# A change to a kernel

A Trainium2 kernel in raw Bass. Each change is traced through the code before it is run; then its result is given, and at the end why.

## The inputs

From the reference program:

~~~python
D_MODEL = 1024
BATCH = 1
SEQ = 1024
DEPTH = 2
A_HEADS = 8
A_HEAD_DIM = 64
A_WIDTH = A_HEADS * A_HEAD_DIM
IDX_HEADS = 8
IDX_DIM = 64
TOPK_MAX = 256
Q_BLOCK = 128
REL_BUCKETS = 32
REL_MAX_DIST = 128
B_HEADS = 4
B_KEY_DIM = 64
B_VAL_DIM = 128
B_KEY_WIDTH = B_HEADS * B_KEY_DIM
B_VAL_WIDTH = B_HEADS * B_VAL_DIM
GATE_RANK = 16
GATE_NORMALIZER = 16.0
GLA_CHUNK = 64
LRU_WIDTH = D_MODEL
LRU_BLOCKS = 4
LRU_BLOCK_DIM = LRU_WIDTH // LRU_BLOCKS
CONV_WIDTH = 4
LRU_C = 8.0
EPS = 1e-6
N_EVEN = (DEPTH + 1) // 2
N_ODD = DEPTH // 2
EVEN_SPLIT_SIZES = (
    A_WIDTH, A_WIDTH, A_WIDTH, A_WIDTH,
    IDX_HEADS * IDX_DIM, IDX_DIM, IDX_HEADS,
    B_KEY_WIDTH, B_KEY_WIDTH, B_VAL_WIDTH,
    B_VAL_WIDTH, GATE_RANK,
)
EVEN_IN = sum(EVEN_SPLIT_SIZES)
MIX_WIDTH_EVEN = A_WIDTH + B_VAL_WIDTH
kernel_name = "hybrid_dsa_gla_rglru_sandwich"
_drawn_inputs = setup_inputs
def setup_inputs(seed: int = 0) -> dict:
    key = jax.random.key(seed)
    ks = jax.random.split(key, 20)
    f32 = jnp.float32
    def nrm(k, shape, scale):
        return jax.random.normal(k, shape, f32) * scale
    u = jax.random.uniform(ks[16], (N_ODD, LRU_WIDTH), f32, 0.9, 0.999)
    a0 = u ** (1.0 / LRU_C)
    return {
        'x': nrm(ks[0], (BATCH, SEQ, D_MODEL), 1.0),
        'rel_bias': nrm(ks[1], (REL_BUCKETS, A_HEADS), 0.2),
        'pre_norm': 1.0 + nrm(ks[2], (DEPTH, D_MODEL), 0.05),
        'post_norm': 1.0 + nrm(ks[3], (DEPTH, D_MODEL), 0.05),
        'even_w_in': nrm(ks[4], (N_EVEN, D_MODEL, EVEN_IN), D_MODEL ** -0.5),
        'even_gate_w2': nrm(ks[5], (N_EVEN, GATE_RANK, B_KEY_WIDTH), GATE_RANK ** -0.5),
        'even_gate_b2': nrm(ks[6], (N_EVEN, B_KEY_WIDTH), 0.1),
        'even_w_out': nrm(ks[7], (N_EVEN, MIX_WIDTH_EVEN, D_MODEL), MIX_WIDTH_EVEN ** -0.5),
        'odd_w_in': nrm(ks[8], (N_ODD, D_MODEL, 2 * LRU_WIDTH), D_MODEL ** -0.5),
        'odd_conv_w': nrm(ks[9], (N_ODD, CONV_WIDTH, LRU_WIDTH), CONV_WIDTH ** -0.5),
        'odd_conv_b': nrm(ks[10], (N_ODD, LRU_WIDTH), 0.02),
        'odd_w_a': nrm(ks[11], (N_ODD, LRU_BLOCKS, LRU_BLOCK_DIM, LRU_BLOCK_DIM), LRU_BLOCK_DIM ** -0.5),
        'odd_b_a': nrm(ks[12], (N_ODD, LRU_WIDTH), 0.02),
        'odd_w_x': nrm(ks[13], (N_ODD, LRU_BLOCKS, LRU_BLOCK_DIM, LRU_BLOCK_DIM), LRU_BLOCK_DIM ** -0.5),
        'odd_b_x': nrm(ks[14], (N_ODD, LRU_WIDTH), 0.02),
        'odd_lambda': jnp.log(a0) - jnp.log1p(-a0),
        'odd_w_out': nrm(ks[15], (N_ODD, LRU_WIDTH, D_MODEL), LRU_WIDTH ** -0.5),
    }
def setup_inputs(seed=0):
    import zlib
    import numpy as np
    out = dict(_drawn_inputs(seed))
    spreads = {}
    factors = {'rel_bias': 3.087, 'odd_b_a': 22.387, 'odd_b_x': 8.0}
    for name, (base, spread) in spreads.items():
        noise = np.random.default_rng([zlib.crc32(name.encode()), seed]).standard_normal(out[name].shape)
        drawn = base * np.exp(spread * noise) if base else spread * noise
        out[name] = __import__('jax').numpy.asarray(drawn.astype(out[name].dtype))
    for name, factor in factors.items():
        out[name] = (out[name] * factor).astype(out[name].dtype)
    return out
~~~

## The kernel

This version passes the check below. Parts that the changes do not touch are left out, as marked.

~~~python
from contextlib import ExitStack, contextmanager
from itertools import zip_longest
import numpy as np
import concourse.bass as bass
from concourse import mybir
F32 = mybir.dt.float32
F32R = mybir.dt.float32r
BF16 = mybir.dt.bfloat16
I32 = mybir.dt.int32
ALU = mybir.AluOpType
ACT = mybir.ActivationFunctionType
P = 128
T = 1024
D = 1024
NT = T // P
KD = D // P
HALF = 512
A_HEADS, A_DIM = 8, 64
PAIRS = A_HEADS // 2
TOPK = 256
B_HEADS, B_KEY, B_VAL = 4, 64, 128
CHUNK = 64
NCH = T // CHUNK
RANK = 16
BUCKETS, MAX_DIST = 32, 128
NEAR = 2 * P
LRU_BLOCKS = 4
EPS = 1e-6
LRU_C = 8.0
NEG = -3.0e38
AQ, AK, AV, AG = 0, 512, 1024, 1536
IQ, IK, BQ, BV, BG, BLR = 2048, 2560, 2632, 3144, 3656, 4168
IW_BLR_AT = 96
QBS = list(range(TOPK // P, NT))
GROUPS = ([2, 5, 7], [3, 4, 6])
COL = {qb: n for n, qb in enumerate(GROUPS[0] + GROUPS[1])}
BITS = 31
LOGIT_SCALE = (A_DIM ** -0.5, 1.0)
def pieces(w):
    return (1, w) if w <= HALF else (2, w // 2)
class Tally:
    def __init__(self, sem):
        self.sem, self.n = sem, 0
    def __call__(self, ins, by=1):
        ins.then_inc(self.sem, by)
        self.n = self.n + by
        return ins
@contextmanager
def rounds(eng, count, *per_round):
    bases = [t.n for t, _ in per_round]
    with eng.Fori(0, count) as i:
        for (t, step), base in zip(per_round, bases):
            t.n = base + i * step
        yield i
    for (t, step), base in zip(per_round, bases):
        t.n = base + count * step
def build(nc, x, rel_bias, pre_norm, post_norm, even_w_in, even_gate_w2, gate_b2, even_w_out,
          odd_w_in, odd_channels, odd_w_a, odd_w_x, odd_w_out, near_buckets, out):
    ctx = ExitStack()
    KB = 1024
    BASE = 16512
    R0, R1, R2, R3 = BASE, BASE + 64 * KB, BASE + 128 * KB, BASE + 168 * KB
    R4 = R3 + 39424
    def at(name, shape, dt, offset):
        return nc.alloc_sbuf_tensor_at(name, shape, dt, offset=offset)
    def dram(name, shape):
        return nc.dram_tensor(name, shape, F32).ap()
    def sem(name):
        return ctx.enter_context(nc.semaphore(name))
# ... lines 70 to 106 left out
    def score_of(qb):
        return score[:, sc_off[qb]:sc_off[qb] + (qb + 1) * P]
    def mask_of(qb):
        return score_of(qb) if qb in QBS else low_mask[:, qb * P:(2 * qb + 1) * P]
# ... lines 111 to 114 left out
    SM = R1 + 62 * KB + 256
# ... lines 116 to 190 left out
    ps = ctx.enter_context(nc.psum_tensor("ps", [P, 8, HALF], F32))
# ... lines 192 to 197 left out
    def row(a):
        return bass.AP(tensor=a.tensor, offset=a.offset, ap=[[0, P], [1, D]])
    C_AV, C_BV, C_BQK, C_AG, C_BG, C_PAIR, C_WOE, C_ODD, C_WOO = 4, 8, 12, 16, 20, 24, 32, 40, 56
    BQK_ORDER = (0, 2, 1, 3)
    def dst_slot(c):
        return c % 4 if c < C_BQK else c % 2
    N_IQ = C_AV + 1
    FIRST = [(c, hf) for hf in range(2) for c in range(N_IQ)]
    PRODUCTS = [("first", q) for q in range(2 * N_IQ)] + [("iw",)]
# ... lines 207 to 211 left out
    BY_DVE = ("first", "iw", "pair")
    def nth_product(*key):
        return PRODUCTS.index(key)
    def low_count(*key):
        return sum(k[0] in BY_DVE for k in PRODUCTS[:nth_product(*key) + 1])
    def copy_count(*key):
        return sum(k[0] not in BY_DVE for k in PRODUCTS[:nth_product(*key) + 1])
    def last_product(c):
        if c < C_AV:
            return nth_product("first", FIRST.index((c, 1)))
        if c < C_BQK:
            i, n = divmod(c - C_AV, 4)
            return nth_product(("av", "bv")[i], n // 2, NT - 1)
        if c < C_AG:
            return nth_product("bqk", BQK_ORDER[c - C_BQK], 1)
        if c < C_PAIR:
            return nth_product("g", c, 1)
        return nth_product("pair", (c - C_PAIR) // 2, 2 + c % 2)
    def before_in_slot(c):
        return c - 4 if c < C_BQK else (c - 4 if c < C_BQK + 2 else c - 2)
    def gla_at(t):
        turned = 7 * t // 4 + 1
        return turned, turned + 1, min(turned + 3, 15)
    INDEXED = []
# ... lines 236 to 276 left out
    ys_hi, ys_lo, mix2_full, post2_rms, post2_done, x2_ready = (sem(n) for n in ("ys_hi", "ys_lo", "mix2_full", "post2_rms", "post2_done", "x2_ready"))
    dve_step, act_step, pool_step, pe_step = sem("dve_step"), sem("act_step"), sem("pool_step"), sem("pe_step")
    ODD_SEQ = [(0, 0), (0, 1), (1, 0), (1, 1), (0, 2), (0, 3), (2, 0), (2, 1),
               (1, 2), (1, 3), (3, 0), (3, 1), (2, 2), (2, 3), (3, 2), (3, 3)]
    ODD_HALVES = [(0, 0), (1, 0), (0, 1), (1, 1)] + [(i, hf) for i in range(2, len(ODD_SEQ)) for hf in range(2)]
    ODD_BANK = [0, 1, 6, 7]
    W2_BANK = [2, 4, 0, 6]
    def odd_half(n, m, hf):
        return ODD_HALVES.index((ODD_SEQ.index((n, m)), hf))
    def evictions(i):
        conv = sum(ODD_SEQ[c][1] < 2 for c, hf in ODD_HALVES[:i + 1])
        return conv, i + 1 - conv
    S_BANK = [2, 4]
    IX_BANK = [2, 4, 6]
    TURN_BANK = [1, 6]
    def PAIR_BANK(p, f):
        return 7 if (p, f) == (0, 1) else 0
    def keys(qb):
        return max(NEAR, (qb + 1) * P)
    NW = PAIRS * NT
    STEPS = NW + 1
# ... lines 298 to 309 left out
    NU, NG = len(UNITS), len(TURNS)
    def nth(u):
        p, e, qb = UNITS[u]
        return p * NT + qb
    def turns_at(a):
        return [g for u in units_at[a] for g in turns_of[u]] if 0 <= a < STEPS else []
    def unit_of(n, e):
        return UNITS.index((n // NT, e, n % NT))
    def buffer_of(u):
        p, e, qb = UNITS[u]
        return (nth(u) + e) % 2 * 2 + e
# ... lines 321 to 327 left out
    def filler(a):
        return FILLERS[a] if a < len(FILLERS) else []
# ... lines 330 to 352 left out
        def load_x(t):
            sp.dma_start(xt0[:, t, :], x[0, t * P:(t + 1) * P, :]).then_inc(x_in[t], 16)
# ... lines 355 to 375 left out
        def store_gla(t):
            sp.wait_ge(gla_scaled, t + 1)
            sp.dma_start(gla_d[t * P:(t + 1) * P, :], g_st[:, t % 2, :]).then_inc(gla_out[t % 2], 16)
# ... lines 379 to 388 left out
        def load_near(p):
            for e in range(2):
                if p >= 2:
                    sp.wait_ge(near_ready, UNITS.index((p - 2, e, NT - 1)) + 1)
                sp.dma_start(near[:, p % 2 * 2 + e, :], bass.AP(tensor=bias_d.tensor, offset=(2 * p + e) * P * 3 * P + P - 1,
                                                                ap=[[3 * P - 1, P], [1, NEAR]])).then_inc(near_in[p % 2 * 2 + e], 16)
# ... lines 395 to 432 left out
        def load_gates(n):
            for g, w in enumerate((odd_w_a, odd_w_x)):
                sp.dma_start(gw_raw[:, g, :, :], w[0, n].rearrange("(k p) e -> p k e", p=P)).then_inc(gw_in, 16)
# ... lines 436 to 521 left out
        def scale_gla(t):
            pool.wait_ge(gla_norm, t + 1)
            gn = g_st[:, t % 2, :].rearrange("p (h n) -> p h n", h=B_HEADS)
            rs = grstd[:, t * B_HEADS:(t + 1) * B_HEADS].unsqueeze(2).to_broadcast([P, B_HEADS, B_VAL])
            pool.tensor_tensor(gn, gn, rs, ALU.mult).then_inc(gla_scaled, 1)
# ... lines 527 to 532 left out
        def near_bias(u):
            p, e, qb = UNITS[u]
            w = min(NEAR, (qb + 1) * P)
            pool.wait_ge(near_in[p % 2 * 2 + e], 16 * (p // 2 + 1))
            if e:
                pool.wait_ge(s_masked[0], nth(u) + 1)
            elif p:
                pool.wait_ge(s_masked[1], nth(u) - NT + 1)
            dst = mask_of(qb)[:, (qb + 1) * P - w:]
            pool.tensor_tensor(dst, nearm[:, qb, NEAR - w:NEAR], near[:, p % 2 * 2 + e, NEAR - w:NEAR], ALU.add).then_inc(near_ready, 1)
# ... lines 543 to 567 left out
        def low_gates(n):
            pool.wait_ge(gw_hi, n + 1)
            pool.tensor_tensor(gwL[:, :, :, :], gw_raw[:, :, :, :], gwH[:, :, :, :].bitcast(F32), ALU.subtract).then_inc(gw_lo, 1)
# ... lines 571 to 579 left out
    def _(act):
        def high(c):
# ... lines 582 to 603 left out
            act.activation(wH[:, dst_slot(c), :, :], raw[:, c % 2, :, :], ACT.Copy).then_inc(w_hi, 1)
        steps = Tally(act_step)
        def own(ins):
            steps(ins)
            act.wait_ge(act_step, steps.n)
        def square(t, tile, ss, junk):
            own(act.activation(junk[:, :], tile, ACT.Square, accum_out=ss[:, t:t + 1]))
        def root(t, ss, done):
            act.activation(rms[:, t:t + 1], ss[:, t:t + 1], ACT.Sqrt, bias=epst, scale=1.0 / D).then_inc(done, 1)
# ... lines 613 to 616 left out
        def norm0(t):
            act.wait_ge(x_in[t], 16)
            square(t, xt0[:, t, :], ssq, junk0)
            root(t, ssq, rms_ready)
        def high_h(t):
            act.wait_ge(h_turned, t + 1)
            b = S_BANK[t % 2]
            act.activation(hH[:, :, t * P:(t + 1) * P], ps[:, b:b + 2, :].rearrange("p b (k n) -> p (b k) n", n=P),
                           ACT.Copy).then_inc(hh_done, 1)
        def high_mixed():
            act.wait_ge(mixed_in, 32)
            act.wait_ge(mixed_pad, 2)
            act.activation(mxH[:, :, :], rawm[:, :, :], ACT.Copy).then_inc(mixed_hi, 1)
        def high_first(q):
            c, hf = FIRST[q]
            cols = slice(hf * HALF, (hf + 1) * HALF)
            act.wait_ge(proj_full, q + 1)
            if c < C_AV:
                act.wait_ge(h_ready, c + 1)
                act.activation(iqH[:, c, cols], ps[:, q % 2, :], ACT.Copy).then_inc(proj_high, 1)
            else:
                act.activation(iwblr[0:A_HEADS, cols], ps[64:64 + A_HEADS, q % 2, :], ACT.Copy)
                act.activation(iwblr[IW_BLR_AT:IW_BLR_AT + RANK, cols], ps[IW_BLR_AT:IW_BLR_AT + RANK, q % 2, :], ACT.Copy)
                act.activation(ikH[0:64, cols], ps[0:64, q % 2, :], ACT.Copy).then_inc(proj_high, 1)
# ... lines 641 to 675 left out
        def relus(qb, c):
            banks, w = pieces((qb + 1) * P)
            for e in range(2):
                n = QBS.index(qb) * A_HEADS + 2 * c + e
                act.wait_ge(sc_full, n + 1)
                if n >= 2:
                    act.wait_ge(acc_done, n - 1)
                b = IX_BANK[n % 3]
                act.activation(relu[:, n % 2, 0:banks * w].rearrange("p (b w) -> p b w", b=banks),
                               ps[:, b:b + banks, 0:w], ACT.Relu).then_inc(relu_done, 1)
        def values_out(name, s, t):
            q = nth_product(name, s, t)
            act.wait_ge(proj_full, q + 1)
            dst = v if name == "av" else bv
            act.activation(dst[:, t, s * NEAR:(s + 1) * NEAR], ps[:, q % 2, 0:NEAR], ACT.Copy).then_inc(proj_copied, 1)
# ... lines 691 to 719 left out
        def exponents(pr):
            if pr:
                act.wait_ge(decs_ready, 1)
            act.wait_ge(cum_ready, 2 * pr + 1)
            act.activation(g_a[:, :], g_c[:, :], ACT.Exp, scale=1.0 / 16).then_inc(exp_ready, 1)
            act.activation(g_b[:, :], g_c[:, :], ACT.Exp, scale=-1.0 / 16).then_inc(exp_ready, 1)
            act.wait_ge(cum_ready, 2 * pr + 2)
            act.activation(g_d[:, :], g_d[:, :], ACT.Exp, scale=-1.0 / 16).then_inc(exp_ready, 1)
# ... lines 728 to 735 left out
        def keys_out(t):
            act.wait_ge(kn_full, t + 1)
            if t >= 2:
                act.wait_ge(u_full, 2 * (t - 1))
            act.activation(kn[:, t % 2, :, :], ps[:, 2, 0:2 * P].rearrange("p (a n) -> p a n", a=2), ACT.Copy).then_inc(kn_ready, 1)
        def gla_result(u):
# ... lines 742 to 752 left out
            act.wait_ge(o_out, u + 1)
            four = slice(u * B_HEADS, (u + 1) * B_HEADS)
            act.activation(grms[:, four], gssq[:, four], ACT.Sqrt, bias=epst, scale=1.0 / B_VAL).then_inc(gla_root, 1)
        for i in range(16):
# ... lines 757 to 770 left out
        def split_pair(p, f):
            hf, j = divmod(f, 2)
            act.wait_ge(proj_full, nth_product("pair", p, f) + 1)
            if p >= 2:
                act.wait_ge(s_full[1], NT * (p - 1))
            act.activation(qkH[p % 2][:, j, hf * HALF:(hf + 1) * HALF], ps[:, PAIR_BANK(p, f), :], ACT.Copy,
                           scale=LOGIT_SCALE[j]).then_inc(proj_high, 1)
        def exponent(u):
            p, e, qb = UNITS[u]
            i, w = buffer_of(u), (qb + 1) * P
            act.wait_ge(max_ready[e], nth(u) + 1)
            act.activation(prob[:, i, 0:w], prob[:, i, 0:w], ACT.Exp, bias=nmx[:, i:i + 1],
                           accum_out=lsum[:, i:i + 1]).then_inc(exp_done[e], 1)
        def copy_turned(g):
            m = TURNS[g][2]
            act.wait_ge(turn_full, g + 1)
            if g < 2:
                for t in range(2):
                    act.wait_ge(gla_out[t], 8 * NT)
            else:
                act.wait_ge(pv_done, g - 1)
            act.activation(pT[:, g % 2, 0:m * P], ps[:, TURN_BANK[g % 2], 0:m * P], ACT.Copy).then_inc(turn_out, 1)
# ... lines 793 to 824 left out
        def split_mix(t):
            if t >= 2:
                act.wait_ge(mix_full, t - 1)
            act.activation(msH[:, t % 2, :, :], mixT[:, :, t * P:(t + 1) * P], ACT.Copy).then_inc(ms_hi, 1)
# ... lines 829 to 847 left out
        def xr_of(n, j, hf):
            i = odd_half(n, j, hf)
            act.wait_ge(odd_full, i + 1)
            if n and hf == 0:
                act.wait_ge(conv_done, 2 * (n - 1) + j + 1)
            act.activation(xr[:, j, 3 + hf * HALF:3 + (hf + 1) * HALF], ps[:, ODD_BANK[i % 4], :], ACT.Copy).then_inc(xr_ready, 1)
        def xch_of(n, j):
            if n:
                act.wait_ge(gate_full, 4 * n)
            act.wait_ge(conv_done, 2 * n + j + 1)
            act.activation(xcH[:, j, :], xc[:, j, :], ACT.Copy).then_inc(xch_done, 1)
        def gate_weights(n):
            act.wait_ge(gw_in, 32 * n + 32)
            if n:
                act.wait_ge(gate_full, 4 * n)
            act.activation(gwH[:, :, :, :], gw_raw[:, :, :, :], ACT.Copy).then_inc(gw_hi, 1)
        def silu_of(n, j):
            if n:
                act.wait_ge(y_done, 2 * (n - 1) + j + 1)
            for hf in range(2):
                i = odd_half(n, 2 + j, hf)
                act.wait_ge(odd_full, i + 1)
                act.activation(silu_g[:, j, hf * HALF:(hf + 1) * HALF], ps[:, ODD_BANK[i % 4], :], ACT.Sigmoid).then_inc(sgg_done, 1)
        def sigmoids(n):
            if n:
                act.wait_ge(y_done, 2 * n)
            for j in range(2):
                for g, dst, bias in ((0, t_r, bias_a), (1, t_i, bias_x)):
                    act.wait_ge(gate_full, 4 * n + 2 * j + g + 1)
                    b = S_BANK[g]
                    act.activation(dst[:, j, :].rearrange("p (b w) -> p b w", b=2), ps[:, b:b + 2, :], ACT.Sigmoid,
                                   bias=bias[:, 2 * n + j:2 * n + j + 1]).then_inc(gate_sig, 1)
        def decays(n):
            act.wait_ge(gate_sig, 4 * n + 4)
            for j in range(2):
                J = 2 * n + j
                act.activation(t_a[:, j, :], t_r[:, j, :], ACT.Exp, scale=lam_n[:, J:J + 1])
                act.activation(y[:, J, :], t_r[:, j, :], ACT.Tanh, scale=lam_p[:, J:J + 1]).then_inc(tanh_done, 1)
        def roots(n):
            for j in range(2):
                act.wait_ge(ratio_done, 2 * n + j + 1)
                act.activation(t_r[:, j, :], y[:, 2 * n + j, :], ACT.Sqrt).then_inc(mult_done, 1)
        def split_y(k):
            if k < 2:
                act.wait_ge(conv_done, 2 * LRU_BLOCKS)
            elif k >= 6:
                act.wait_ge(input_gated, 2 * LRU_BLOCKS)
            act.wait_ge(y_done, k + 1)
            act.activation(ysH[k][:, :], y[:, k, :], ACT.Copy).then_inc(ys_hi, 1)
        act.wait_ge(lam_3, 1)
        high(C_ODD + 2)
        for j in range(2):
            xr_of(0, j, 0)
        gate_weights(0)
        for j in range(2):
            xr_of(0, j, 1)
            high(C_ODD + 3 + j)
        for j in range(2):
            xch_of(0, j)
        for n in range(LRU_BLOCKS):
            if n + 1 < LRU_BLOCKS:
                for j in range(2):
                    for hf in range(2):
                        xr_of(n + 1, j, hf)
                    high(C_ODD + ODD_SEQ.index((n + 1, j)) + 3)
            sigmoids(n)
            if n + 1 < LRU_BLOCKS:
                gate_weights(n + 1)
            decays(n)
            if n + 1 < LRU_BLOCKS:
                silu_of(n, 0)
                high(C_ODD + ODD_SEQ.index((n, 2)) + 3)
                for j in range(2):
                    xch_of(n + 1, j)
                roots(n)
                silu_of(n, 1)
                if n + 2 < LRU_BLOCKS:
                    high(C_ODD + ODD_SEQ.index((n, 3)) + 3)
        n = LRU_BLOCKS - 1
        for k in range(2):
            high(C_WOO + k)
            split_y(k)
        split_y(2)
        silu_of(n, 0)
        split_y(3)
        roots(n)
        high(C_WOO + 2)
        split_y(4)
        split_y(5)
        silu_of(n, 1)
        high(C_WOO + 3)
        split_y(6)
        high(C_WOO + 4)
        split_y(7)
        for k in range(5, KD):
            high(C_WOO + k)
        for t in range(NT):
            b = W2_BANK[t % 4]
            act.wait_ge(mix2_full, t + 1)
            own(act.activation(junk3[:, :].rearrange("p (b w) -> p b w", b=2), ps[:, b:b + 2, :], ACT.Square, accum_out=ssq[:, t:t + 1]))
            root(t, ssq, post2_rms)
    @block.vector
    def _(dve):
        steps = Tally(dve_step)
        def own(ins):
            steps(ins)
            dve.wait_ge(dve_step, steps.n)
        def scale_x(t):
            dve.wait_ge(rms_ready, t + 1)
            own(dve.reciprocal(rstd[:, t:t + 1], rms[:, t:t + 1]))
            if t >= 2:
                dve.wait_ge(h_turned, t - 1)
            dve.scalar_tensor_tensor(hn0[:, t % 2, :], xt0[:, t, :], rstd[:, t:t + 1], wpre0[:, :],
                                     ALU.mult, ALU.mult).then_inc(h_ready, 1)
        def low_h(t):
            dve.wait_ge(hh_done, t + 1)
            b = S_BANK[t % 2]
            toks = slice(t * P, (t + 1) * P)
            dve.tensor_tensor(hL[:, :, toks], ps[:, b:b + 2, :].rearrange("p b (k n) -> p (b k) n", n=P),
                              hH[:, :, toks].bitcast(F32), ALU.subtract).then_inc(hl_done, 1)
        def low_first(q):
            c, hf = FIRST[q]
            cols = slice(hf * HALF, (hf + 1) * HALF)
            dve.wait_ge(proj_high, q + 1)
            if c < C_AV:
                dve.wait_ge(h_ready, c + 5)
                dve.tensor_tensor(iqL[:, c, cols], ps[:, q % 2, :], iqH[:, c, cols].bitcast(F32), ALU.subtract).then_inc(proj_free, 1)
            else:
                dve.tensor_tensor(ikL[0:64, cols], ps[0:64, q % 2, :], ikH[0:64, cols].bitcast(F32), ALU.subtract).then_inc(proj_free, 1)
        dve.wait_ge(small_in, 16)
        for t in range(NT):
            scale_x(t)
            if t == 7:
                low_first(0)
            if t:
                low_h(t - 1)
        low_first(1)
        low_h(7)
        for q in range(2, 2 * N_IQ):
            low_first(q)
        dve.wait_ge(proj_full, nth_product("iw") + 1)
        dve.tensor_scalar(wq[:, :, :].rearrange("p t h -> p (t h)"), ps[:, nth_product("iw") % 2, 0:NT * A_HEADS], float(np.float32(8 ** -0.5)), A_DIM ** -0.5,
                          ALU.mult, ALU.mult).then_inc(proj_free, 1)
        dve.wait_ge(proj_free, low_count("iw"))
        n = 0
        for qb in QBS:
            w = (qb + 1) * P
            for h in range(A_HEADS):
                dve.wait_ge(relu_done, n + 1)
                if h == 0:
                    dve.tensor_scalar(score_of(qb), relu[:, n % 2, 0:w], wq[:, qb, h:h + 1], None, ALU.mult).then_inc(acc_done, 1)
                else:
                    dve.wait_ge(acc_done, n)
                    dve.scalar_tensor_tensor(score_of(qb), relu[:, n % 2, 0:w], wq[:, qb, h:h + 1], score_of(qb),
                                             ALU.mult, ALU.add).then_inc(acc_done, 1)
                n += 1
        dve.wait_ge(diag_done, len(QBS))
        cand_f = cand[:, :].bitcast(F32)
        def count(qb, threshold, op, dst):
            j = COL[qb]
            return steps(dve.tensor_scalar(junk1[:, j % 3, 0:(qb + 1) * P], score_of(qb), threshold, None, op, ALU.add,
                                           accum_out=dst[:, j:j + 1]))
        def settle(g, i):
            cols = slice(3 * g, 3 * g + 3)
            own(dve.tensor_scalar(rej[:, cols], cnt[:, cols], float(TOPK), float(1 << (BITS - 1 - i)), ALU.is_lt, ALU.mult))
            if i < BITS - 1:
                own(dve.scalar_tensor_tensor(cand[:, cols], cand[:, cols], 1 << (BITS - 2 - i), rej[:, cols],
                                             ALU.bitwise_xor, ALU.bitwise_xor))
            else:
                own(dve.tensor_tensor(cand[:, cols], cand[:, cols], rej[:, cols], ALU.bitwise_xor))
        def gates_summed(pr):
            dve.wait_ge(ln_ready, pr + 1)
            g_l, g_n = ((g_a, g_b), (kdec[:, 1, :], g_b1))[pr]
            own(dve.scalar_tensor_tensor(g_l[:, :], g_l[:, :], 0.0, g_n[:, :], ALU.min, ALU.subtract))
            dve.tensor_tensor_scan(g_c[:, :], reset[:, :], g_l[:, :], 0.0, ALU.mult, ALU.add).then_inc(cum_ready, 1)
            dve.wait_ge(cum_ready, 2 * pr + 1)
            gc = g_c[:, :].rearrange("p (c n) -> p c n", n=CHUNK)
            last = gc[:, :, CHUNK - 1:CHUNK].to_broadcast([P, NCH, CHUNK])
            dve.tensor_tensor(g_d[:, :].rearrange("p (c n) -> p c n", n=CHUNK), gc, last, ALU.subtract).then_inc(cum_ready, 1)
        def keys_decayed(pr):
            dve.wait_ge(exp_ready, 3 * pr + 1)
            dve.wait_ge(proj_copied, copy_count("bqk", 2 + pr, 1))
            dve.tensor_copy(decay[:, pr, :], g_a[:, CHUNK - 1:T:CHUNK])
            dve.scalar_tensor_tensor(bqk[:, pr, :], bqk[:, pr, :], B_KEY ** -0.5, g_a[:, :], ALU.mult, ALU.mult)
            dve.wait_ge(exp_ready, 3 * pr + 2)
            dve.tensor_tensor(kdec[:, pr, :], bqk[:, 2 + pr, :], g_b[:, :], ALU.mult)
            dve.wait_ge(exp_ready, 3 * pr + 3)
            dve.tensor_tensor(bqk[:, 2 + pr, :], bqk[:, 2 + pr, :], g_d[:, :], ALU.mult).then_inc(decs_ready, 1)
        def norm_of(t):
            dve.wait_ge(gla_root, t + 1)
            four = slice(t * B_HEADS, (t + 1) * B_HEADS)
            dve.reciprocal(grstd[:, four], grms[:, four]).then_inc(gla_norm, 1)
        def gla_step(t):
            dve.wait_ge(gla_const, 4)
            dve.wait_ge(att_full, t + 1)
            if t >= 2:
                dve.wait_ge(o_full, t - 1)
            dve.copy_predicated(att[:, t % 2, :, :], tri[:, :].unsqueeze(1).to_broadcast([P, B_HEADS, P]),
                                ps[:, 3, :].rearrange("p (h n) -> p h n", h=B_HEADS)).then_inc(att_ready, 1)
            for c in (2 * t, 2 * t + 1):
                if c == NCH - 1:
                    break
                dve.wait_ge(u_full, c + 1)
                if c:
                    dve.wait_ge(st_ready, c)
                if c >= 3:
                    dve.wait_ge(o_full, (c - 3) // 2 + 1)
                for pr in range(2):
                    for e in range(2):
                        rows = slice(64 * e, 64 * e + 64)
                        ins = dve.scalar_tensor_tensor(state[rows, (c + 1) % 4, pr, :], state[rows, c % 4, pr, :],
                                                       decay[rows, pr, c:c + 1],
                                                       ps[rows, 6 + c % 2, pr * 2 * B_VAL + e * B_VAL:pr * 2 * B_VAL + (e + 1) * B_VAL],
                                                       ALU.mult, ALU.add)
                ins.then_inc(st_ready, 1)
        def beside(n):
            if n == 24:
                dve.wait_ge(gla_const, 1)
                gates_summed(0)
            if n == 28:
                keys_decayed(0)
                gates_summed(1)
            if n == 32:
                keys_decayed(1)
            for t in range(NT):
                if n == 34 + 3 * t:
                    gla_step(t)
                if n == 39 + 3 * t:
                    norm_of(t)
        for g in range(2):
            for qb in GROUPS[g]:
                count(qb, 0.0, ALU.is_ge, cnt)
            dve.wait_ge(dve_step, steps.n)
        own(dve.tensor_scalar(rej[:, :], cnt[:, :], float(TOPK), -1.0, ALU.is_lt, ALU.mult))
        own(dve.tensor_scalar(cand[:, :], rej[:, :], 1 << 30, None, ALU.bitwise_xor))
        for g in range(2):
            for qb in GROUPS[g]:
                count(qb, cand_f[:, COL[qb]:COL[qb] + 1], ALU.is_ge, cnt)
            dve.wait_ge(dve_step, steps.n)
        for i in range(BITS - 1):
            for g in range(2):
                settle(g, i)
                for qb in GROUPS[g]:
                    count(qb, cand_f[:, COL[qb]:COL[qb] + 1], ALU.is_ge, cnt)
                beside(2 * i + g)
        for n in range(2 * (BITS - 1), 2 * BITS):
            beside(n)
        for g in range(2):
            settle(g, BITS - 1)
        for g in range(2):
            for qb in GROUPS[g]:
                count(qb, cand_f[:, COL[qb]:COL[qb] + 1], ALU.is_gt, cnt)
            dve.wait_ge(dve_step, steps.n)
        own(dve.tensor_scalar(need[:, :], cnt[:, :], -1.0, float(TOPK), ALU.mult, ALU.add))
        def make_mask(qb):
            w, j = (qb + 1) * P, COL[qb]
            th = cand_f[:, j:j + 1]
            own(dve.tensor_scalar(eqt[:, 0:w], score_of(qb), th, None, ALU.is_equal))
            own(dve.tensor_tensor_scan(rank[:, 0:w], onet.to_broadcast([P, w]), eqt[:, 0:w], 0.0, ALU.mult, ALU.add))
            own(dve.scalar_tensor_tensor(rank[:, 0:w], rank[:, 0:w], need[:, j:j + 1], eqt[:, 0:w], ALU.is_le, ALU.mult))
            own(dve.scalar_tensor_tensor(rank[:, 0:w], score_of(qb), th, rank[:, 0:w], ALU.is_gt, ALU.add))
            dve.tensor_scalar(mask_of(qb), rank[:, 0:w], -1.0, -NEG, ALU.add, ALU.mult).then_inc(mask_ready, 1)
            dve.wait_ge(mask_ready, QBS.index(qb) + 1)
        def odd_decay():
            dve.wait_ge(lam_1, 1)
            own(dve.tensor_scalar(lam_p, lam_e, 2.0, None, ALU.add))
            own(dve.reciprocal(lam_p, lam_p))
            own(dve.tensor_tensor(lam_e, lam_e, lam_p, ALU.mult))
            own(dve.tensor_tensor(lam_z, lam_e, lam_e, ALU.mult))
            own(dve.tensor_scalar(lam_p, lam_z, 1.0 / 17, 1.0 / 15, ALU.mult, ALU.add))
            for d in (13, 11, 9, 7, 5, 3, 1):
                own(dve.tensor_tensor(lam_p, lam_p, lam_z, ALU.mult))
                own(dve.tensor_scalar(lam_p, lam_p, 1.0 / d, None, ALU.add))
            own(dve.scalar_tensor_tensor(lam_p, lam_p, 2.0, lam_e, ALU.mult, ALU.mult))
            own(dve.tensor_scalar(lam_n, lam, -1.0, 0.0, ALU.mult, ALU.max))
            own(dve.tensor_tensor(lam_p, lam_p, lam_n, ALU.add))
            own(dve.tensor_scalar(lam_n, lam_p, -LRU_C, None, ALU.mult))
            dve.tensor_scalar(lam_p, lam_p, LRU_C, None, ALU.mult).then_inc(lam_3, 1)
        def low_pair_result(p, f):
            hf, j = divmod(f, 2)
            cols = slice(hf * HALF, (hf + 1) * HALF)
            dve.wait_ge(proj_high, 2 * N_IQ + 4 * p + f + 1)
            dve.scalar_tensor_tensor(qkL[p % 2][:, j, cols], ps[:, PAIR_BANK(p, f), :], LOGIT_SCALE[j], qkH[p % 2][:, j, cols].bitcast(F32),
                                     ALU.mult, ALU.subtract).then_inc(proj_free, 1)
        def masked(u):
            p, e, qb = UNITS[u]
            i, w = buffer_of(u), (qb + 1) * P
            banks, wb = pieces(w)
            b = S_BANK[e]
            dve.wait_ge(s_full[e], nth(u) + 1)
            dve.wait_ge(near_ready, u + 1)
            if nth(u) >= 2:
                dve.wait_ge(turn_full, turns_of[unit_of(nth(u) - 2, e)][-1] + 1)
            dve.tensor_tensor_reduce(out=prob[:, i, 0:w].rearrange("p (b w) -> p b w", b=banks),
                                     in0=ps[:, b:b + banks, 0:wb],
                                     in1=mask_of(qb).rearrange("p (b w) -> p b w", b=banks),
                                     scale=1.0, scalar=NEG, op0=ALU.add, op1=ALU.max,
                                     accum_out=mx[:, i:i + 1]).then_inc(s_masked[e], 1)
            dve.wait_ge(s_masked[e], nth(u) + 1)
            dve.tensor_scalar(nmx[:, i:i + 1], mx[:, i:i + 1], -1.0, None, ALU.mult).then_inc(max_ready[e], 1)
        def inverse(u):
            e, i = UNITS[u][1], buffer_of(u)
            dve.wait_ge(exp_done[e], nth(u) + 1)
            own(dve.reciprocal(rl[:, i:i + 1], lsum[:, i:i + 1]))
        def attended(u):
            p, e, qb = UNITS[u]
            i = buffer_of(u)
            dve.wait_ge(pv_done, turns_of[u][-1] + 1)
            cols = slice((2 * p + e) * A_DIM, (2 * p + e + 1) * A_DIM)
            dve.tensor_scalar(a_nat[:, qb, cols], ps[:, 7, e * A_DIM:(e + 1) * A_DIM],
                              rl[:, i:i + 1], None, ALU.mult).then_inc(out_done, 1)
        for f in range(2):
            low_pair_result(0, f)
        for a in range(STEPS + 2):
            n0, n1 = a, a - 1
            if a == 1:
                for hf in range(2):
                    dve.wait_ge(gate_out[hf], 16 * KD)
            if n0 < NW:
                masked(unit_of(n0, 0))
            for p, f in ended:
                if ended[p, f] == a - 1:
                    low_pair_result(p, f)
            if 0 <= n0 - 1 < NW:
                inverse(unit_of(n0 - 1, 0))
            if 0 <= n1 - 2 < NW:
                attended(unit_of(n1 - 2, 1))
            if 0 <= n1 < NW:
                masked(unit_of(n1, 1))
            if 0 <= n1 - 1 < NW:
                inverse(unit_of(n1 - 1, 1))
            if 0 <= n0 - 1 < NW:
                attended(unit_of(n0 - 1, 0))
            if a + 2 < NT:
                make_mask(a + 2)
            if a == 26:
                odd_decay()
        for k in range(KD):
            dve.wait_ge(mixT_full, k + 1)
            dve.wait_ge(silu_done, k + 1)
            b = S_BANK[k % 2]
            dve.tensor_tensor(mixT[:, k, :].rearrange("p (b w) -> p b w", b=2), ps[:, b:b + 2, :],
                              sg[:, k % 2, :].rearrange("p (b w) -> p b w", b=2), ALU.mult).then_inc(mix_done, 1)
        dve.wait_ge(row_in, 32)
        def after(t, b, weight, full_rms, xt, tmp, x_in_sems, posts, xs, wait_out=None):
            dve.wait_ge(full_rms, t + 1)
            own(dve.reciprocal(rstd[:, t:t + 1], rms[:, t:t + 1]))
            if wait_out is not None:
                wait_out()
            dve.scalar_tensor_tensor(tmp[:, t % 2, :].rearrange("p (b w) -> p b w", b=2), ps[:, b:b + 2, :], rstd[:, t:t + 1],
                                     weight[:, :].rearrange("p (b w) -> p b w", b=2), ALU.mult, ALU.mult).then_inc(posts, 1)
            dve.wait_ge(posts, t + 1)
            dve.wait_ge(x_in_sems[t % 2], 16 * (t // 2 + 1))
            dst = xt if wait_out is None else tmp
            dve.tensor_tensor(dst[:, t % 2, :], xt[:, t % 2, :], tmp[:, t % 2, :], ALU.add).then_inc(xs, 1)
        for t in range(NT + 1):
            if t < NT:
                after(t, S_BANK[t % 2], wpost, post_rms, xt1, tmp1, x1_in, post_done, x1_ready)
                dve.wait_ge(rms1_ready, t + 1)
                own(dve.reciprocal(rstd[:, t:t + 1], rms[:, t:t + 1]))
                if t >= 2:
                    dve.wait_ge(h1_turned, t - 1)
                dve.scalar_tensor_tensor(hn1[:, t % 2, :], xt1[:, t % 2, :], rstd[:, t:t + 1], wpre1[:, :],
                                         ALU.mult, ALU.mult).then_inc(h1_ready, 1)
            if t:
                u = t - 1
                dve.wait_ge(h1h_done, u + 1)
                toks = slice(u * P, (u + 1) * P)
                for i in range(2):
                    ins = dve.tensor_tensor(h1L[i][:, :, toks], ps[:, 6 + i, :].rearrange("p (k n) -> p k n", n=P),
                                            h1H[:, 4 * i:4 * i + 4, toks].bitcast(F32), ALU.subtract)
                ins.then_inc(h1l_done, 1)
        dve.wait_ge(mix_full, NT)
        dve.memset(xr[:, :, 0:3], 0.0).then_inc(xr_pad, 1)
        def convolve(n, j):
            J = 2 * n + j
            if n:
                dve.wait_ge(input_gated, 2 * (n - 1) + j + 1)
            dve.wait_ge(xr_pad, 1)
            dve.wait_ge(xr_ready, evictions(odd_half(n, j, 1))[0])
            own(dve.tensor_scalar(xc[:, j, :], xr[:, j, 0:T], conv_w[:, J:J + 1, 0], conv_b[:, J:J + 1], ALU.mult, ALU.add))
            for i in range(1, 4):
                ins = dve.scalar_tensor_tensor(xc[:, j, :], xr[:, j, i:i + T], conv_w[:, J:J + 1, i], xc[:, j, :], ALU.mult, ALU.add)
                if i < 3:
# ... lines 1232 to 1234 left out
        def low_conv(n, j):
            dve.wait_ge(xch_done, 2 * n + j + 1)
            dve.tensor_tensor(xcL[:, j, :], xc[:, j, :], xcH[:, j, :].bitcast(F32), ALU.subtract).then_inc(xcl_done, 1)
        def gate_input(n, j):
            dve.wait_ge(gate_sig, 4 * n + 2 * j + 2)
            dve.tensor_tensor(t_i[:, j, :], t_i[:, j, :], xc[:, j, :], ALU.mult).then_inc(input_gated, 1)
        def ratio(n, j):
            dve.wait_ge(tanh_done, 2 * n + j + 1)
            own(dve.tensor_tensor(t_r[:, j, :], t_a[:, j, :], t_a[:, j, :], ALU.mult))
            dve.scalar_tensor_tensor(y[:, 2 * n + j, :], t_r[:, j, :], 1.0, y[:, 2 * n + j, :], ALU.add, ALU.mult).then_inc(ratio_done, 1)
        def silu_half(n, j, hf):
            i = odd_half(n, 2 + j, hf)
            cols = slice(hf * HALF, (hf + 1) * HALF)
            dve.wait_ge(sgg_done, evictions(i)[1])
            dve.tensor_tensor(silu_g[:, j, cols], ps[:, ODD_BANK[i % 4], :], silu_g[:, j, cols], ALU.mult).then_inc(silu_g_done, 1)
        def recur(n, j):
            dve.wait_ge(mult_done, 2 * n + j + 1)
            dve.wait_ge(input_gated, 2 * n + j + 1)
            own(dve.tensor_tensor(t_i[:, j, :], t_i[:, j, :], t_r[:, j, :], ALU.mult))
            own(dve.tensor_tensor_scan(y[:, 2 * n + j, :], t_a[:, j, :], t_i[:, j, :], 0.0, ALU.mult, ALU.add))
        def gated(n, j):
            dve.wait_ge(silu_g_done, 4 * n + 2 * j + 2)
            dve.tensor_tensor(y[:, 2 * n + j, :], y[:, 2 * n + j, :], silu_g[:, j, :], ALU.mult).then_inc(y_done, 1)
        def low_y(k):
            dve.wait_ge(ys_hi, k + 1)
            dve.tensor_tensor(ysL[k][:, :], y[:, k, :], ysH[k][:, :].bitcast(F32), ALU.subtract).then_inc(ys_lo, 1)
# ... lines 1261 to 1303 left out
            def stored():
                if t >= 2:
                    dve.wait_ge(o2_out[t % 2], 16 * (t // 2))
            after(t, W2_BANK[t % 4], wpost2, post2_rms, xt2, tmp2, x2_in, post2_done, x2_ready, stored)
    @block.tensor
    def _(pe):
        steps = Tally(pe_step)
        def own(ins):
            steps(ins)
            pe.wait_ge(pe_step, steps.n)
        def three(dst, lhs, rhs, k, nk):
            (lH, lL), (rH, rL) = lhs, rhs
            pe.matmul(dst, lH, rH, start=k == 0, stop=False)
            pe.matmul(dst, lH, rL, start=False, stop=False)
            return pe.matmul(dst, lL, rH, start=False, stop=k == nk - 1)
        def weights_first(bank, weights, hf, xs=(lambda k: hH[:, k, :], lambda k: hL[:, k, :]), ks=range(KD)):
            cols = slice(hf * HALF, (hf + 1) * HALF)
            for k in ks:
                last = three(ps[:, bank, :], [w[:, k, :] for w in weights], [h(k)[:, cols] for h in xs], k, KD)
            return last
        def bank_free(q):
            key = PRODUCTS[q - 2]
            if key[0] in BY_DVE:
                pe.wait_ge(proj_free, low_count(*key))
            else:
                pe.wait_ge(proj_copied, copy_count(*key))
        def column_half(c, q, hf):
            s = dst_slot(c)
            pe.wait_ge(w_lo, c + 1)
            bank_free(q)
            weights_first(q % 2, (wH[:, s], wL[:, s]), hf).then_inc(proj_full, 1)
        def token_tile(name, i, t):
            c = {"av": C_AV, "bv": C_BV}[name] + 2 * i
            slot, q = dst_slot(c), nth_product(name, i, t)
            pe.wait_ge(w_lo, c + 2)
            bank_free(q)
            toks = slice(t * P, (t + 1) * P)
            for k in range(KD):
                last = three(ps[:, q % 2, 0:NEAR], (hH[:, k, toks], hL[:, k, toks]),
                             (wH[:, slot:slot + 2, k, :], wL[:, slot:slot + 2, k, :]), k, KD)
            last.then_inc(proj_full, 1)
# ... lines 1345 to 1347 left out
        def turn_h(t, src, first_bank, full):
            for k in range(KD):
                last = pe.transpose(ps[:, first_bank + k // 4, k % 4 * P:(k % 4 + 1) * P], src[:, t % 2, k * P:(k + 1) * P], ident[:, :])
            last.then_inc(full, 1)
        def turn_x(t):
            pe.wait_ge(h_ready, t + 1)
            if t >= 2:
                pe.wait_ge(hl_done, t - 1)
            turn_h(t, hn0, S_BANK[t % 2], h_turned)
        def first_chunk(q):
            c, hf = FIRST[q]
            if c < C_AV:
                pe.wait_ge(w_lo, c + 1)
            else:
                pe.wait_ge(mixed_lo, 1)
            pe.wait_ge(hl_done, 4 * hf + 4)
            if q >= 2:
                pe.wait_ge(proj_free, q - 1)
            weights_first(q % 2, (wH[:, c], wL[:, c]) if c < C_AV else (mxH, mxL), hf).then_inc(proj_full, 1)
# ... lines 1367 to 1380 left out
        def head_product(e, b, w, q, k):
            rows = slice(64 * e, 64 * e + 64)
            (qh, ql), (kh, kl) = [t[rows] for t in q], [t[rows] for t in k]
            banks, wb = pieces(w)
            for i in range(banks):
                cols = slice(i * wb, (i + 1) * wb)
                yield pe.matmul(ps[:, b + i, 0:wb], qh, kh[:, cols], start=True, stop=False)
                yield pe.matmul(ps[:, b + i, 0:wb], qh, kl[:, cols], start=False, stop=False)
                yield pe.matmul(ps[:, b + i, 0:wb], ql, kh[:, cols], start=False, stop=True)
        def side_by_side(products):
            last = [None, None]
            for pair in zip_longest(*products):
                for e, ins in enumerate(pair):
                    if ins is not None:
                        last[e] = ins
            return last
        def head_scores(qb, c):
            toks = slice(qb * P, (qb + 1) * P)
            n = QBS.index(qb) * A_HEADS + 2 * c
            if n >= 2:
                pe.wait_ge(relu_done, n - 1)
            both = side_by_side([head_product(e, IX_BANK[(n + e) % 3], (qb + 1) * P, (iqH[:, c, toks], iqL[:, c, toks]), (ikH, ikL))
                                 for e in range(2)])
            for ins in both:
                ins.then_inc(sc_full, 1)
# ... lines 1406 to 1410 left out
        for name, i in (("av", 1), ("bv", 0), ("bv", 1)):
            if name == "bv" and i == 0:
                pe.wait_ge(acc_done, len(QBS) * A_HEADS)
            for t in range(NT):
                token_tile(name, i, t)
        rank_rows = slice(IW_BLR_AT, IW_BLR_AT + RANK)
        pe.wait_ge(w2_in, 64)
        for pr in range(2):
# ... lines 1419 to 1426 left out
        def gla_turn(t):
            toks = slice(t * P, (t + 1) * P)
            if t == 0:
                pe.wait_ge(decs_ready, 2)
# ... lines 1431 to 1439 left out
            for h in (0, 2, 1, 3):
                rows = slice(h % 2 * 64, h % 2 * 64 + 64)
                last = pe.matmul(ps[:, 3, h * P:(h + 1) * P], kdec[rows, h // 2, toks], bqk[rows, h // 2, toks],
                                 start=True, stop=True)
# ... lines 1444 to 1446 left out
        def gla_update(t):
            pe.wait_ge(kn_ready, t + 1)
            for cc in range(2):
                c = 2 * t + cc
                if c >= 2:
                    pe.wait_ge(st_ready, c - 1)
                rows = slice(cc * CHUNK, (cc + 1) * CHUNK)
                for pr in range(2):
                    last = pe.matmul(ps[:, 6 + cc, pr * NEAR:(pr + 1) * NEAR], kn[rows, t % 2, pr, :],
                                     bv[rows, t, pr * NEAR:(pr + 1) * NEAR], start=True, stop=True)
                last.then_inc(u_full, 1)
        def gla_output(u):
# ... lines 1459 to 1462 left out
            for h in (0, 2, 1, 3):
                cols = slice(h * B_VAL, (h + 1) * B_VAL)
                rows = slice(h % 2 * 64, h % 2 * 64 + 64)
                for cc in range(2):
                    c = 2 * u + cc
                    out_rows = slice(cc * CHUNK, (cc + 1) * CHUNK)
                    pe.matmul(ps[out_rows, 4 + u % 2, cols],
                              bqk[rows, h // 2, c * CHUNK:(c + 1) * CHUNK], state[rows, c % 4, h // 2, :],
# ... lines 1471 to 1495 left out
        def head_logits(a):
            products = [iter(()), iter(())]
            for u in units_at[a]:
                p, e, qb = UNITS[u]
                pe.wait_ge(proj_free, low_count("pair", p, 1 if qb < NT // 2 else 3))
                if nth(u):
                    pe.wait_ge(s_masked[e], nth(u))
                toks = slice(qb * P, (qb + 1) * P)
                h, l = qkH[p % 2], qkL[p % 2]
                products[e] = head_product(e, S_BANK[e], keys(qb), (h[:, 0, toks], l[:, 0, toks]), (h[:, 1, :], l[:, 1, :]))
# ... lines 1506 to 1508 left out
        def turn(g):
            u, first, m = TURNS[g]
            p, e, qb = UNITS[u]
            if first == 0:
                pe.wait_ge(exp_done[e], nth(u) + 1)
            if g >= 2:
                pe.wait_ge(turn_out, g - 1)
            for i in range(m):
                last = pe.transpose(ps[:, TURN_BANK[g % 2], i * P:(i + 1) * P],
                                    prob[:, buffer_of(u), (first + i) * P:(first + i + 1) * P], ident[:, :])
            last.then_inc(turn_full, 1)
        def weigh(g):
            u, first, m = TURNS[g]
            p, e, qb = UNITS[u]
            pe.wait_ge(turn_out, g + 1)
            if first == 0 and u:
                pe.wait_ge(out_done, u)
            for i in range(m):
                kb = first + i
                last = pe.matmul(ps[:, 7, 0:P], pT[:, g % 2, i * P:(i + 1) * P], v[:, kb, p * P:(p + 1) * P],
                                 start=kb == 0, stop=kb == qb)
            last.then_inc(pv_done, 1)
# ... lines 1531 to 1560 left out
        def out_tile(t, s, mh, ml, woh, wol, lo_done, freed, full):
            pe.wait_ge(lo_done, t + 1)
            if freed is not None:
                pe.wait_ge(freed, t - 1)
            for hf in range(2):
                cols = slice(hf * HALF, (hf + 1) * HALF)
                for k in range(KD):
                    last = three(ps[:, S_BANK[s] + hf, :], (mh[:, s, k, :], ml[:, s, k, :]), (woh[:, k, cols], wol[:, k, cols]), k, KD)
            last.then_inc(full, 1)
        def turn_h1(t, s):
            pe.wait_ge(h1_ready, t + 1)
            if not (isinstance(t, int) and t == 0):
                pe.wait_ge(h1l_done, t)
            for k in range(KD):
                last = pe.transpose(ps[:, 6 + k // 4, k % 4 * P:(k % 4 + 1) * P], hn1[:, s, k * P:(k + 1) * P], ident[:, :])
            last.then_inc(h1_turned, 1)
# ... lines 1577 to 1584 left out
        def odd_chunk(i):
            c, hf = ODD_HALVES[i]
            if hf == 0:
                pe.wait_ge(w_lo, C_ODD + c + 1)
            if i >= 4:
                conv, gates = evictions(i - 4)
                if ODD_SEQ[ODD_HALVES[i - 4][0]][1] < 2:
                    pe.wait_ge(xr_ready, conv)
                else:
                    pe.wait_ge(silu_g_done, gates)
            weights_first(ODD_BANK[i % 4], (w_slot_H[c % 3], w_slot_L[c % 3]), hf,
                          xs=(lambda k: h1H[:, k, :], lambda k: h1L[k // 4][:, k % 4, :])).then_inc(odd_full, 1)
        def block_gates(n):
            pe.wait_ge(xcl_done, 2 * n + 2)
            pe.wait_ge(gw_lo, n + 1)
            for j in range(2):
                for g in range(2):
                    if 4 * n + 2 * j >= 2:
                        pe.wait_ge(gate_sig, 4 * n + 2 * j + g - 1)
                    for hf in range(2):
                        cols = slice(hf * HALF, (hf + 1) * HALF)
                        for k in range(2):
                            last = three(ps[:, S_BANK[g] + hf, :],
# ... lines 1608 to 1623 left out
        def final_part(t, k):
            toks = slice(t * P, (t + 1) * P)
            for hf in range(2):
                cols = slice(hf * HALF, (hf + 1) * HALF)
                last = three(ps[:, W2_BANK[t % 4] + hf, :], (ysH[k][:, toks], ysL[k][:, toks]), (w2oH[k][:, cols], w2oL[k][:, cols]), k, KD)
            return last
# ... lines 1630 to 1645 left out
_WHOLE = ["x", "rel_bias", "pre_norm", "post_norm", "even_w_in", "even_gate_w2", "even_w_out", "odd_w_in",
          "odd_w_a", "odd_w_x", "odd_w_out"]
def laid_out(inputs):
    arrays = {name: np.ascontiguousarray(inputs[name]) for name in _WHOLE}
    def columns(a):
        a = np.asarray(a)
        return np.moveaxis(a.reshape(*a.shape[:-1], -1, P), (-1, -2), (0, 1)).reshape(P, -1)
    arrays["odd_channels"] = np.ascontiguousarray(np.concatenate(
        [columns(inputs[n][0]) for n in ("odd_conv_w", "odd_conv_b", "odd_b_a", "odd_b_x", "odd_lambda")], axis=1))
    arrays["gate_b2"] = np.ascontiguousarray(columns(inputs["even_gate_b2"][0]))
    arrays["near_buckets"] = near_bucket_table()
    return arrays
# ... lines 1658 to 1670 left out
def kernel(**inputs):
# ... lines 1672 to 1676 left out
    for name, a in arrays.items():
        feeds[f"in_{name}"] = a
        args[name] = nc.dram_tensor(f"in_{name}", a.shape, mybir.dt.from_np(a.dtype), kind="ExternalInput").ap()
    args["out"] = nc.dram_tensor("out_0", (1, T, D), F32, kind="ExternalOutput").ap()
# ... lines 1681 to 1684 left out
~~~

## The check

Each version is built for the chip and then run in the instruction-level simulator with its race detector on. The run must end, and the outputs must be finite and agree with the reference within bounds. A version can fail by a data race, a semaphore race, a deadlock, NaN or inf, wrong values, a read of memory that it has not written, or a refusal by the build. The simulator fills memory that was never written with NaN and refuses most reads of bytes that still belong to an earlier tile. The race detector takes semaphore waits and drains, with what follows from them, as order. Queue order serves between TensorE's matmuls and transposes, except in the row-tile case below; on another engine it does not order a compute instruction's write after an earlier compute instruction's read, whatever the distance. It also counts as data races, when nothing orders them, two engines on one PSUM bank and 32-partition quadrant, reads included; two matmuls from different row tiles of one tiling mode into one bank and quadrant; and two Pool instructions in which different Q7 cores both read or both write the same 16 partitions, the cores being counted from each operand's start partition. A wait on an engine's compute instruction covers its earlier compute instructions. Most reads of SBUF or PSUM bytes last written under another tensor's name are refused, padding included.

## Change 1, to the kernel above

~~~diff
--- before.py
+++ after.py
@@ -1007,8 +1007,9 @@
             j = COL[qb]
             return steps(dve.tensor_scalar(junk1[:, j % 3, 0:(qb + 1) * P], score_of(qb), threshold, None, op, ALU.add,
                                            accum_out=dst[:, j:j + 1]))
-        def settle(g, i):
-            cols = slice(3 * g, 3 * g + 3)
+        def settle(i):
+            cols = slice(0, 6)
+            dve.wait_ge(dve_step, steps.n)
             own(dve.tensor_scalar(rej[:, cols], cnt[:, cols], float(TOPK), float(1 << (BITS - 1 - i)), ALU.is_lt, ALU.mult))
             if i < BITS - 1:
                 own(dve.scalar_tensor_tensor(cand[:, cols], cand[:, cols], 1 << (BITS - 2 - i), rej[:, cols],
@@ -1085,15 +1086,16 @@
                 count(qb, cand_f[:, COL[qb]:COL[qb] + 1], ALU.is_ge, cnt)
             dve.wait_ge(dve_step, steps.n)
         for i in range(BITS - 1):
+            settle(i)
             for g in range(2):
-                settle(g, i)
                 for qb in GROUPS[g]:
+                    if g:
+                        dve.wait_ge(dve_step, steps.n - 2)
                     count(qb, cand_f[:, COL[qb]:COL[qb] + 1], ALU.is_ge, cnt)
                 beside(2 * i + g)
         for n in range(2 * (BITS - 1), 2 * BITS):
             beside(n)
-        for g in range(2):
-            settle(g, BITS - 1)
+        settle(BITS - 1)
         for g in range(2):
             for qb in GROUPS[g]:
                 count(qb, cand_f[:, COL[qb]:COL[qb] + 1], ALU.is_gt, cnt)
~~~

### Trace

1. The diff, hunk by hunk.
   - `settle(g, i)` becomes `settle(i)`: `cols` is 0:6 of `rej`, `cnt` and `cand`, with a leading `dve.wait_ge(dve_step, steps.n)`.
   - In the `BITS - 1` loop one `settle(i)` precedes both groups, and each group 1 count is preceded by a wait for `steps.n - 2`. This touches `junk1` slots, `cnt` and `dve_step`.
   - The final pair of settles becomes one `settle(BITS - 1)`.

2. Arithmetic. Do the six columns see the same bits? `COL` maps 2,5,7 to 0,1,2 and 3,4,6 to 3,4,5, so 0:6 is the union of the two old slices. At i=0, `float(1 << 30)` marks rejection and the next trial bit is `1 << 29`. At i=15 they are `1 << 15` and `1 << 14`; at i=29, `1 << 1` and `1 << 0`. The final settle uses `1 << 0` with the plain xor. Each column gets 31 settles, each reading the count of the preceding candidate, so the values are identical. Dtypes and operators are unchanged.

3. `cnt` into settle. The counts are not individually waited for. Let S be `steps.n` after a settle with no helper step following. Group 0 gives S+1 to S+3, and group 1 gives S+4 to S+6. The next settle waits for S+6 before reading `cnt[:, 0:6]`, which covers every count. For i=0 the preceding group loop already waited. That wait also protects `cand`, which the counts read as a pointer scalar. Both settle instructions go through `own`, so new `rej` and `cand` are complete before their readers. The Trainium skill's VectorE page warns that such a read is stale without a semaphore, and here the semaphore is present.

4. `junk1` reuse. Does group 1 overwrite slot `j % 3` before group 0 has finished with it?
   - j=3, slot 0: `steps.n` is S+3, the wait is S+1, which is the count with j=0.
   - j=4, slot 1: `steps.n` is S+4, the wait is S+2, j=1.
   - j=5, slot 2: `steps.n` is S+5, the wait is S+3, j=2.
   Each matches the last writer of its slot. Group 0 of the next trip follows the S+6 wait. Trips 0, 15 and 29 have the same shape.

5. Helper steps can shift those numbers. `beside(24)`, after group 0 at i=12, calls `gates_summed(0)`, whose `own` raises the count to S+4 and waits for it. All group 0 counts are then complete. The waits before group 1 are S+2, S+3 and S+4, already met, and safe. `beside(28)` at i=14 calls `gates_summed(1)` with the same effect. The other helpers do not touch `steps`.

6. The removed settles also fenced helper instructions between groups. Is an unowned helper pair now exposed? Within one trip, the even and odd calls that both act are 42/43, 48/49 and 54/55: `norm_of` then `gla_step`. The first reads `grms` and writes `grstd`; the second writes `att` and `state`. They share no named destination or input.

7. Consecutive `gla_step` calls are at 34, 37, 40, up to 55, always in different trips. The leading settle wait alone does not cover an odd `beside`, which follows the last count. The first `own` inside settle is issued after it and covers it. State carry also waits `st_ready`, and `att` reuse waits `o_full`.

8. `keys_decayed(0)` at 28 and `keys_decayed(1)` at 32 write `decay`, read first at 34. The settle at i=17 lies between. Inside `beside(28)`, the `own` in `gates_summed(1)` orders the old `g_d` read before its new write. ACT's `g_c` reads are covered by the `exp_ready` waits through 3. PE reads `kdec` and `bqk` after `decs_ready`. Parts of `gla_turn` are left out, but its `decs_ready` wait is printed.

9. Semaphore race or deadlock? Every shown increment of `dve_step` is on a VectorE instruction. The Trainium skill gives that queue as strict FIFO, and the check says that a wait covers earlier instructions. A threshold of `steps.n - 2` names an issued increment even while later ones are pending, so it is reachable. No engine's cross-engine wait or increment moves.

10. After the loop, `beside(60)` runs `norm_of(7)`, and the final settle waits for all counts and owns its two instructions. The `is_gt` counts then start with slots free, and their per-group waits remain. `need` sees complete `cnt`.

11. No fault was found. The riskiest access is the group 1 write to `junk1[:, j % 3, ...]` while later group 0 counts may be in flight; `dve.wait_ge(dve_step, steps.n - 2)` closes it by waiting for exactly the previous user of the slot. The forecast is a pass, with matching values.

Verdict before the run: it passes the check (chance of passing: 95 in 100).

### Result

The version passed the check. It also gave the right result on a Trainium2 chip.

## Why change 1 passed

A near version failed with a data race:

~~~text
RaceCondition: Single-core race (core 0)
WRITE(junk1_92) without proper synchronization with prior op WRITE(junk1_92) which is DVE instruction #100, but this WRITE is only synchronized with DVE instructions through #99.
[cut]
~~~

From that version to this one:

~~~diff
--- before.py
+++ after.py
@@ -1090,4 +1090,6 @@
             for g in range(2):
                 for qb in GROUPS[g]:
+                    if g:
+                        dve.wait_ge(dve_step, steps.n - 2)
                     count(qb, cand_f[:, COL[qb]:COL[qb] + 1], ALU.is_ge, cnt)
                 beside(2 * i + g)
~~~

The weakest place is the reuse of the three `junk1` slots. `count` writes `junk1[:, j % 3, ...]`, and columns 3, 4, 5 of group 1 land on slots 0, 1, 2, just used by columns 0, 1, 2. Before the change, `settle(g, i)` stood between the groups, and its `own` waited for a later `dve_step` value, so group 0 was complete. The merged `settle(i)` runs once per trip and no longer separates them.

`dve.wait_ge(dve_step, steps.n - 2)` restores the order. With S the tally after the settle, the waits are S+1, S+2 and S+3, each the count that last wrote that slot. After a helper `own` they are one higher, so still sufficient. The next trip's group 0 is covered by the leading wait in `settle`.

The near version lacks exactly these two lines, and its message reports a `junk1_92` write whose prior write is DVE #100, with synchronization only through #99. The reading is likely that #99 is the settle's last instruction, #100 the column 0 count, and the later write column 3's. The deciding rule comes from the check and the message: queue order on VectorE does not order these two writes, so a semaphore wait or an explicit drain must. The near version's effect on a chip is not run.

The trace in hindsight. Step 4 decided it: waits S+1, S+2, S+3 against slots 0, 1, 2, the same buffer the near version's message names. One phrase is false. Step 11 says the wait is for "exactly the previous user of the slot". In trips i=12 and i=14 `gates_summed` adds one step, so the waits are S+2, S+3, S+4 while the previous users are S+1, S+2, S+3; they over-cover, as step 5 had counted for i=12. The helper pairs 42/43, 48/49, 54/55 and the 31 settles recount correctly. Step 8 touches `gla_turn`, partly left out, but uses its printed `decs_ready` wait. The pass settles the doubts about helpers and values for the simulator; the separate chip result confirms the values there.

To carry over. When per-group steps that end in a semaphore wait are merged into one, check whether that wait also protected a rotating scratch buffer between groups, and recount each replacement threshold against the last writer of the slot, including trips where a helper advances the same tally.
